# A change to a kernel

A Trainium2 kernel in raw Bass. Each change is traced through the code before it is run; then its result is given, and at the end why.

## The inputs

From the reference program:

~~~python
D_MODEL = 1024
BATCH = 1
SEQ = 512
DEPTH = 1
HEAD_DIM = 64
A_HEADS = 4
IDX_HEADS = 8
IDX_DIM = 32
DSA_TOPK_MAX = 256
B_HEADS = 4
B_KV_HEADS = 2
WINDOW = 128
C_HEADS = 4
MOBA_BLOCK = 256
MOBA_TOPK = 3
MOBA_Q_CHUNK = 64
D_HEADS = 4
Q_BLOCK = 128
N_BRANCH = 4
BRANCH_WIDTH = 4 * HEAD_DIM
PEER_HEADS = 8
N_KEYS = 128
N_EXPERTS = N_KEYS * N_KEYS
PEER_QDIM = 128
PEER_TOPK = 16
PEER_CHUNK = 128
LN_EPS = 1e-5
NEG_INF = -1e30
DEEPNORM_ALPHA = (2 * DEPTH) ** 0.25
DEEPNORM_BETA = (8 * DEPTH) ** -0.25
IN_WIDTHS = (
    A_HEADS * HEAD_DIM, HEAD_DIM, HEAD_DIM,
    IDX_HEADS * IDX_DIM, IDX_DIM, IDX_HEADS,
    B_HEADS * HEAD_DIM, B_KV_HEADS * HEAD_DIM, B_KV_HEADS * HEAD_DIM,
    C_HEADS * HEAD_DIM, C_HEADS * HEAD_DIM, C_HEADS * HEAD_DIM,
    D_HEADS * HEAD_DIM, D_HEADS * HEAD_DIM, D_HEADS * HEAD_DIM,
    N_BRANCH * D_MODEL,
)
IN_COLS = sum(IN_WIDTHS)
V_COLUMN_GROUPS = (2, 8, 11, 14)
kernel_name = 'hybrid_dsa_swa_moba_stickbreak_peer'
def setup_inputs(seed: int = 0) -> dict:
    key = jax.random.key(seed)
    ks = jax.random.split(key, 13)
    nrm = lambda k, shape: jax.random.normal(k, shape, jnp.float32)
    x = nrm(ks[0], (BATCH, SEQ, D_MODEL))
    bounds = np.concatenate([[0], np.cumsum(IN_WIDTHS)])
    col_scale = np.ones((IN_COLS,), np.float32)
    for gi in V_COLUMN_GROUPS:
        col_scale[bounds[gi]:bounds[gi + 1]] = DEEPNORM_BETA
    w_in = nrm(ks[1], (DEPTH, D_MODEL, IN_COLS)) * (D_MODEL ** -0.5) * jnp.asarray(col_scale)
    w_branch = nrm(ks[2], (DEPTH, N_BRANCH, BRANCH_WIDTH, D_MODEL)) * (BRANCH_WIDTH ** -0.5 * DEEPNORM_BETA)
    w_out = nrm(ks[3], (DEPTH, D_MODEL, D_MODEL)) * (D_MODEL ** -0.5 * DEEPNORM_BETA)
    attn_sinks = 0.5 * nrm(ks[4], (DEPTH, B_HEADS))
    ln1_g = 1.0 + 0.02 * nrm(ks[5], (DEPTH, D_MODEL))
    ln1_b = 0.02 * nrm(ks[6], (DEPTH, D_MODEL))
    peer_wq = nrm(ks[7], (DEPTH, D_MODEL, PEER_HEADS * PEER_QDIM)) * (D_MODEL ** -0.5)
    peer_subkeys = nrm(ks[8], (DEPTH, PEER_HEADS, 2, N_KEYS, PEER_QDIM // 2)) * ((PEER_QDIM // 2) ** -0.5)
    peer_u = nrm(ks[9], (DEPTH, N_EXPERTS, D_MODEL)) * (D_MODEL ** -0.5 * DEEPNORM_BETA)
    peer_v = nrm(ks[10], (DEPTH, N_EXPERTS, D_MODEL)) * ((PEER_HEADS * PEER_TOPK) ** -0.5 * DEEPNORM_BETA)
    ln2_g = 1.0 + 0.02 * nrm(ks[11], (DEPTH, D_MODEL))
    ln2_b = 0.02 * nrm(ks[12], (DEPTH, D_MODEL))
    return {'x': x, 'w_in': w_in, 'w_branch': w_branch, 'w_out': w_out, 'attn_sinks': attn_sinks,
            'ln1_g': ln1_g, 'ln1_b': ln1_b, 'peer_wq': peer_wq, 'peer_subkeys': peer_subkeys,
            'peer_u': peer_u, 'peer_v': peer_v, 'ln2_g': ln2_g, 'ln2_b': ln2_b}
def setup_inputs(seed=0):
    import zlib
    import numpy as np
    out = dict(_drawn_inputs(seed))
    spreads = {}
    factors = {'attn_sinks': 8.0,
     'ln1_g': 2.697,
     'ln1_b': 2.731,
     'peer_wq': 4.89,
     'peer_subkeys': 4.872,
     'peer_u': 5.183,
     'peer_v': 4.875,
     'ln2_g': 2.827,
     'ln2_b': 2.887}
    for name, (base, spread) in spreads.items():
        noise = np.random.default_rng([zlib.crc32(name.encode()), seed]).standard_normal(out[name].shape)
        drawn = base * np.exp(spread * noise) if base else spread * noise
        out[name] = jnp.asarray(drawn.astype(out[name].dtype))
    for name, factor in factors.items():
        out[name] = (out[name] * factor).astype(out[name].dtype)
    return out
~~~

## The kernel

This version passes the check below. Parts that the changes do not touch are left out, as marked.

~~~python
import concourse.bass as bass
from concourse import mybir
F32 = mybir.dt.float32
F32R = mybir.dt.float32r
U32 = mybir.dt.uint32
ALU = mybir.AluOpType
ACT = mybir.ActivationFunctionType
P = 128
S = 512
NT = S // P
DM = 1024
KC = DM // P
# ... lines 13 to 20 left out
ALPHA = 2.0 ** 0.25
EPS = 1e-5
# ... lines 23 to 31 left out
U_OUT = N_ATT + N_MERGE
U_WQ = U_OUT + KC
U_EXP = U_WQ + KC
# ... lines 35 to 50 left out
GATE_GROUP, GELU_GROUP = 16, 4
# ... lines 52 to 104 left out
def peer_block(nc, xT, x_rows, w_units, u_units, v_rows, u_rows, sinks, ln1_g, ln1_b, subk, ln2_g, ln2_b,
# ... lines 106 to 109 left out
    raw = at("raw", 0, [P, RAW, DM])
    w_hi = at("w_hi", 16, [P, RAW, DM], F32R)
    w_lo = at("w_lo", 32, [P, RAW, DM], F32R)
# ... lines 113 to 116 left out
    v_tok = at("v_tok", R + 24, [P, 6, NT, P])
# ... lines 118 to 122 left out
    bias = ls[0]
# ... lines 124 to 140 left out
    stats = small[:, 56:104].rearrange("p (t a s) -> p t a s", t=4, a=2)
    mean_var = small[:, 104:112].rearrange("p (t s) -> p t s", t=4)
    var_eps = small[:, 112:116]
    stdev = small[:, 116:120]
    rstd = small[:, 120:124]
    newton = small[:, 124:128]
    y_hi = [at(f"y_hi{g}", R + kb, [P, S], F32R) for g, kb in enumerate((32, 34, 0, 2, 4, 6, 8, 10))]
    y_lo = [at(f"y_lo{g}", R + kb, [P, S], F32R) for g, kb in enumerate((12, 14, 18, 20, 22, 26, 28, 30))]
    x_tok = at("x_tok", R + 68, [P, NT, DM])
# ... lines 150 to 153 left out
    wq_hi = at("wq_hi", R + 36, [P, RAW, DM], F32R)
    wq_lo = at("wq_lo", R + 52, [P, RAW, DM], F32R)
    ln_g = at("ln_g", R + 0, [P, DM])
    ln_b = at("ln_b", R + 4, [P, DM])
# ... lines 158 to 162 left out
    sub = at("sub", R + 36, [P, NT, 2 * EH * NK])
# ... lines 164 to 184 left out
    u_got = [at(f"u_got{i}", R + kb, [P, DM]) for i, kb in enumerate((36, 40, 116, 44, 48))]
    v_got = [at(f"v_got{i}", R + 84 + 4 * i, [P, DM]) for i in range(V_SLOTS)]
    own = [at(f"own{i}", R + 108 + 4 * i, [P, DM]) for i in range(2)]
# ... lines 188 to 192 left out
    ln2_gt = at("ln2_gt", 72, [P, DM])
    ln2_bt = at("ln2_bt", 76, [P, DM])
    ps = nc.alloc_psum_tensor("ps", [P, 8, S], F32)
    def sem(name):
        return nc.alloc_semaphore(name)
    const_in, kidx_in, xtok_in, ln_in, sk_in, ln2_in, out_done = (sem(n) for n in (
        "const_in", "kidx_in", "xtok_in", "ln_in", "sk_in", "ln2_in", "out_done"))
    x_in = [sem(f"x_in{i}") for i in range(4)]
    raw_in = [sem(f"raw_in{i}") for i in range(RAW)]
    hi_done, lo_done, unit_done, bank_read = (sem(n) for n in ("hi_done", "lo_done", "unit_done", "bank_read"))
    x_hi, x_lo, consts, const_step, dve_step = (sem(n) for n in (
        "x_hi", "x_lo", "consts", "const_step", "dve_step"))
    score_full, relu_done, idx_added = (sem(n) for n in ("score_full", "relu_done", "idx_added"))
    item_scores, item_read, t_full, t_read_act, t_read_dve, vt_full, vt_read = (sem(n) for n in (
        "item_scores", "item_read", "t_full", "t_read_act", "t_read_dve", "vt_full", "vt_read"))
    nbias_set, exp_done, sink_exp, rinv_set, probs_set = (sem(n) for n in (
        "nbias_set", "exp_done", "sink_exp", "rinv_set", "probs_set"))
    abs_set, stick_exp, stick_ln, softplus_set, weight_exp = (sem(n) for n in (
        "abs_set", "stick_exp", "stick_ln", "softplus_set", "weight_exp"))
    pv_done, y_set = sem("pv_done"), sem("y_set")
    y_hi_set, y_lo_set, sig_kept, branch_full, prod_set, merge_step, m_hi_set, m_set = (sem(n) for n in (
        "y_hi_set", "y_lo_set", "sig_kept", "branch_full", "prod_set", "merge_step", "m_hi_set", "m_set"))
    mix_full, norm1_set = sem("mix_full"), sem("norm1_set")
    ffn_full, norm2_set, scaled2_set, last_set = (sem(n) for n in ("ffn_full", "norm2_set", "scaled2_set", "last_set"))
    var_set, std_set, h_set, hT_full, hT_hi, hT_lo = (sem(n) for n in (
        "var_set", "std_set", "h_set", "hT_full", "hT_hi", "hT_lo"))
    sk_zero, sk_hi_set, sk_lo_set, q_hi_set, q_lo_set, sub_full, sub_set = (sem(n) for n in (
        "sk_zero", "sk_hi_set", "sk_lo_set", "q_hi_set", "q_lo_set", "sub_full", "sub_set"))
    lo_pool, lo_dve = sem("lo_pool"), sem("lo_dve")
    gelu_out = [sem(f"gelu_out{i}") for i in range(2)]
    route_step, gexp_in, gexp_done, pick_set, pickT_full, pickT_set = (sem(n) for n in (
        "route_step", "gexp_in", "gexp_done", "pick_set", "pickT_full", "pickT_set"))
    match_set, right_act, right_dve, gate_full, gate_read = (sem(n) for n in (
        "match_set", "right_act", "right_dve", "gate_full", "gate_read"))
    stage_out = [sem(f"stage_out{i}") for i in range(2)]
    eid_set, dot_done, own_gelu, fma_done, own_x = (sem(n) for n in (
        "eid_set", "dot_done", "own_gelu", "fma_done", "own_x"))
    u_in = [sem(f"u_in{i}") for i in range(U_SLOTS)]
    v_in = [sem(f"v_in{i}") for i in range(V_SLOTS)]
    gate_back = [sem(f"gate_back{i}") for i in range(2)]
    gelu_back = [sem(f"gelu_back{i}") for i in range(2)]
    gh_set, gh_hi_set, gh_lo_set, var2_set, std2_set, out_set, shift_set, last_full = (sem(n) for n in (
        "gh_set", "gh_hi_set", "gh_lo_set", "var2_set", "std2_set", "out_set", "shift_set", "last_full"))
    def wait_lo(engine, n):
        if n < U_EXP + LO_AHEAD:
            engine.wait_ge(lo_done, n + 1)
        else:
            first = U_EXP + LO_AHEAD
            if n < first + P:
                engine.wait_ge(lo_pool, n - first + 1)
            else:
                engine.wait_ge(lo_dve, n - first - P + 1)
    def hi_of(n):
        return (wq_hi if U_WQ <= n < U_WQ + RAW else w_hi)[:, n % RAW, :]
    def lo_of(n):
        return (wq_lo if U_WQ <= n < U_WQ + RAW else w_lo)[:, n % RAW, :]
    def pair_slot(p):
        return Y_SLOT[HEADS[2 * p][0]] + p % 2
# ... lines 251 to 256 left out
    with nc.Block() as block:
        @block.sync
        def _(sp):
# ... lines 260 to 269 left out
            for n in range(RAW, U_OUT):
                load_unit(n, w_units[n])
                if n == U_OUT - 6:
                    sp.wait_ge(y_lo_set, 8)
                    sp.dma_start(x_tok[:], x_rows.rearrange("(t p) d -> p t d", p=P)).then_inc(xtok_in, 16)
            for n in range(U_OUT, U_OUT + 4):
                load_unit(n, w_units[n])
            sp.wait_ge(unit_done, U_OUT)
            sp.dma_start(ln_g[:], ln1_g.to_broadcast([P, DM])).then_inc(ln_in, 16)
            sp.dma_start(ln_b[:], ln1_b.to_broadcast([P, DM])).then_inc(ln_in, 16)
            sp.wait_ge(sk_zero, 1)
            for half in range(2):
                sp.dma_start(sk_raw[HD * half:HD * half + HD, :, NK * half:NK * half + NK],
                             subk[half]).then_inc(sk_in, 16)
            for n in range(U_OUT + 4, U_EXP):
                load_unit(n, w_units[n])
            def load_gates(g, part):
                if g >= 2:
                    sp.wait_ge(gh_set, GATE_GROUP * (g - 1))
                slot = g % 2
                if g == 0:
                    half = GATE_GROUP // 2
                    first = (P - KEPT, 0)[part]
                    sp.dma_start(gate_in[slot][:, :, half * part:half * part + half, :],
                                 gate_d[:, :, first:first + half, :].rearrange("b p j t -> p b j t"))\
# ... lines 295 to 300 left out
            def load_gelu(m):
                sp.wait_ge(gh_set, GELU_GROUP * (m - 1))
# ... lines 303 to 316 left out
            for j in range(P):
                load_unit(U_VAL + j, v_rows[:, (j - KEPT) % P, :])
                if j == 5:
                    sp.wait_ge(unit_done, U_VAL)
                    sp.dma_start(ln2_gt[:], ln2_g.to_broadcast([P, DM])).then_inc(ln2_in, 16)
                    sp.dma_start(ln2_bt[:], ln2_b.to_broadcast([P, DM])).then_inc(ln2_in, 16)
# ... lines 323 to 327 left out
            for t in range(NT):
                if t < NT - 1:
                    sp.wait_ge(out_set, t + 1)
                    sp.dma_start(out[t * P:(t + 1) * P, :], x_tok[:, t, :]).then_inc(out_done, 16)
            for a in range(2):
                cols = slice(S * a, S * a + S)
                sp.wait_ge(last_set, a + 1)
                sp.dma_start(out[(NT - 1) * P:NT * P, cols], x_tok[:, NT - 1, cols]).then_inc(out_done, 16)
            sp.wait_ge(out_done, 16 * (NT + 1))
        @block.gpsimd
        def _(pool):
            step = [0]
            def link(ins):
                step[0] += 1
                ins.then_inc(const_step, 1)
                pool.wait_ge(const_step, step[0])
            def select(t, op, fill, base, pattern, mult):
                link(pool.affine_select(out=t, in_=t, compare_op=op, fill=fill, base=base, pattern=pattern,
                                        channel_multiplier=mult))
            def split_lo(n, in_loop=0):
                pool.wait_ge(hi_done, in_loop + n + 1)
                pool.tensor_tensor(lo_of(n), raw[:, n % RAW, :], hi_of(n).bitcast(F32),
                                   ALU.subtract).then_inc(lo_done, 1)
            def times_g(t, g_tile, norm_sem, done):
                pool.wait_ge(norm_sem, t + 1)
                pool.tensor_tensor(x_tok[:, t, :], x_tok[:, t, :], g_tile[:], ALU.mult).then_inc(done, 1)
# ... lines 354 to 375 left out
            for n in range(4, U_EXP + LO_AHEAD):
                if n == U_WQ + RAW:
                    pool.wait_ge(sk_hi_set, 1)
                    pool.tensor_tensor(sk_lo[:], sk_raw[:], sk_hi[:].bitcast(F32), ALU.subtract)\
                        .then_inc(sk_lo_set, 1)
                if n == U_OUT + 4:
                    pool.wait_ge(unit_done, U_OUT)
                    pool.memset(sk_raw[:], 0.0).then_inc(sk_zero, 1)
                split_lo(n)
            def expert_lo(k):
                n = U_EXP + k + LO_AHEAD
                pool.wait_ge(hi_done, n + 1)
                pool.tensor_tensor(w_lo[:, n % RAW, :], raw[:, n % RAW, :], w_hi[:, n % RAW, :].bitcast(F32),
                                   ALU.subtract).then_inc(lo_pool, 1)
            def get_u(e):
                if e >= U_SLOTS:
                    pool.wait_ge(dot_done, e - U_SLOTS + 1)
                elif e == 3:
# ... lines 394 to 421 left out
            for t in range(NT - 1):
                times_g(t, ln2_gt, norm2_set, scaled2_set)
                pool.wait_ge(scaled2_set, t + 1)
                pool.tensor_tensor(x_tok[:, t, :], x_tok[:, t, :], ln2_bt[:], ALU.add).then_inc(out_set, 1)
        @block.scalar
        def _(act):
            def split_hi(n):
                act.wait_ge(raw_in[n % RAW], 16 * (n // RAW + 1))
                if U_WQ <= n < U_WQ + RAW:
                    act.wait_ge(prod_set, 4 * KC)
                elif U_WQ + RAW <= n < U_EXP:
                    act.wait_ge(unit_done, n - 2 * RAW + 1)
                elif n >= RAW:
                    act.wait_ge(unit_done, n - RAW + 1)
                act.activation(hi_of(n), raw[:, n % RAW, :], ACT.Copy).then_inc(hi_done, 1)
            def projected(n):
                kind, k = UNITS[n]
                act.wait_ge(unit_done, n + 1)
                act.activation(projT[:, k, :] if kind == "proj" else gates[:, k, :], ps[:, n % 2, :], ACT.Copy)\
                    .then_inc(bank_read, 1)
            def v_to_tokens(n):
                act.wait_ge(vt_full, V_ORDER.index(n) + 1)
                act.activation(v_tok[:, V_UNITS[n][1]], ps[:, n % 2, :].rearrange("p (t c) -> p t c", t=NT),
                               ACT.Copy).then_inc(vt_read, 1)
            def relu_scores(first):
                for s in range(first, first + 4):
# ... lines 448 to 451 left out
                    act.activation(tmp[:, s % 2, :n], index_bank(s)[:, :n], ACT.Relu, scale=IDX_SCALE)\
                        .then_inc(relu_done, 1)
            def exponents(s):
                kind, i, n = kind_of(s), s % 4, keys_of(kind_of(s), s % 4)[1]
                if kind != "D":
                    act.wait_ge(nbias_set, soft_item(s) + 1)
                    for ab in range(2):
                        act.activation(row[s % 2][:, ab, :n], row[s % 2][:, ab, :n], ACT.Exp, scale=SCALE,
                                       bias=nbias[:, ab, i:i + 1], accum_out=rsum[:, ab, i:i + 1]).then_inc(exp_done, 1)
                    if kind == "B":
                        for ab in range(2):
                            h = HEADS[2 * (s // 4) + ab][1]
                            act.activation(esink[:, ab, i:i + 1], sink_t[:, h:h + 1], ACT.Exp,
                                           bias=nbias[:, ab, i:i + 1]).then_inc(sink_exp, 1)
                    act.wait_ge(rinv_set, soft_item(s) + 1)
                    for ab in range(2):
                        act.activation(row[s % 2][:, ab, :n], row[s % 2][:, ab, :n], ACT.Copy,
                                       scale=rinv[:, ab, i:i + 1]).then_inc(probs_set, 1)
                else:
# ... lines 471 to 475 left out
                    act.activation(ls[s % 2][:, :, :n], ls[s % 2][:, :, :n], ACT.Exp, scale=-SCALE).then_inc(stick_exp, 1)
                    act.wait_ge(stick_exp, s - 8 + 1)
                    act.activation(ls[s % 2][:, :, :n], ls[s % 2][:, :, :n], ACT.Ln, bias=1.0).then_inc(stick_ln, 1)
# ... lines 479 to 533 left out
            for k, (kind, c) in enumerate(MERGE):
# ... lines 535 to 539 left out
                if kind == "gate":
                    act.wait_ge(unit_done, n + 1)
# ... lines 542 to 544 left out
                elif c + 1 < NH:
# ... lines 546 to 548 left out
            for n in range(U_OUT, U_WQ - HI_AHEAD):
# ... lines 550 to 553 left out
            def root(t, var_sem, std_sem):
                act.wait_ge(var_sem, t + 1)
                act.activation(stdev[:, t:t + 1], var_eps[:, t:t + 1], ACT.Sqrt).then_inc(std_sem, 1)
# ... lines 557 to 561 left out
            for k in range(RAW):
                split_hi(U_WQ + k)
# ... lines 564 to 568 left out
            split_hi(U_WQ + 4)
            split_hi(U_WQ + 5)
# ... lines 571 to 573 left out
            split_hi(U_WQ + 6)
            split_hi(U_WQ + 7)
            for h in range(EH):
                n = U_WQ + h
                if n + HI_AHEAD >= U_EXP:
                    split_hi(n + HI_AHEAD)
                act.wait_ge(unit_done, n + 1)
# ... lines 581 to 585 left out
            def gelu_of(j):
                act.wait_ge(unit_done, U_EXP + j + 1)
# ... lines 588 to 600 left out
            def scale_match(q):
# ... lines 602 to 604 left out
                for t in range(4):
                    tok = slice(4 * quad + t, 4 * quad + t + 1)
                    ins = act.activation(right[:, s, t, :], match[:, s, t, :], ACT.Copy, scale=g_T[:, tok])
# ... lines 608 to 628 left out
            for b in range(1, NT):
# ... lines 630 to 646 left out
            def finish_norm(t):
                root(t, var2_set, std2_set)
                act.wait_ge(shift_set, t + 1)
                act.activation(x_tok[:, t, :], x_tok[:, t, :], ACT.Identity, scale=rstd[:, t:t + 1],
                               bias=newton[:, t:t + 1]).then_inc(norm2_set, 1)
            def gh_high(j):
                act.wait_ge(gh_set, j + 1)
                if j >= 4:
                    act.wait_ge(unit_done, U_VAL + j - 3)
                act.activation(gh_hi[:, j % 4, :], gh[:, j % 2, :], ACT.Copy).then_inc(gh_hi_set, 1)
# ... lines 657 to 660 left out
                    take_gates(N_QUAD - 1)
                if j >= P - 3:
                    gh_high(j - (P - 3))
            act.wait_ge(dot_done, P)
            act.activation(h_own[:], h_own[:], ACT.Gelu).then_inc(own_gelu, 1)
            for j in range(P):
                if U_VAL + j + HI_AHEAD < U_END:
                    split_hi(U_VAL + j + HI_AHEAD)
                if j + 3 < P:
                    gh_high(j + 3)
                if j == FMA_END + 1:
                    finish_norm(0)
# ... lines 673 to 683 stand in the diff
            def link(ins):
                step[0] += 1
                ins.then_inc(dve_step, 1)
                dve.wait_ge(dve_step, step[0])
            for c in range(0, KC, 2):
                dve.wait_ge(x_hi, c // 2 + 1)
                dve.tensor_tensor(tok_lo[:, c:c + 2, :], x_raw[:, c:c + 2, :], tok_hi[:, c:c + 2, :].bitcast(F32),
                                  ALU.subtract).then_inc(x_lo, 1)
            dve.wait_ge(const_in, 16)
            link(dve.tensor_scalar(sink8, sink_t, 1.0 / SCALE, None, ALU.mult))
            dve.wait_ge(consts, 1)
            link(dve.tensor_copy(dist_a[:, 0:P], dist[:, S - P:S]))
            dve.wait_ge(vt_read, 1)
            for s in range(3 * IH):
# ... lines 698 to 702 left out
                if h == 0:
                    ins = dve.tensor_scalar(acc, tmp[:, s % 2, :n], w, None, ALU.mult)
                else:
                    ins = dve.scalar_tensor_tensor(acc, tmp[:, s % 2, :n], w, acc, ALU.mult, ALU.add)
                ins.then_inc(idx_added, 1)
                dve.wait_ge(idx_added, s + 1)
                if h == IH - 1:
                    link(dve.tensor_tensor(dist_a[:, o + n - P:o + n], dist_a[:, o + n - P:o + n], unseen[:], ALU.add))
            def choose_keys(r):
# ... lines 712 to 716 left out
                if r % (TOPK // 8) == TOPK // 8 - 1:
                    link(dve.tensor_scalar(left_over, left_over, 0.5 * (TAKEN + UNSEEN), BIG, ALU.is_gt, ALU.mult))
                    link(dve.tensor_tensor(left_over, left_over, dist[:, S - n:S], ALU.add))
            def scores(s):
                kind, i, p = kind_of(s), s % 4, s // 4
                n = keys_of(kind, i)[1]
                if kind != "D":
                    if i == 0 or kind == "A":
# ... lines 725 to 727 left out
                        for ab in range(2):
                            slope = SLOPE[kind][HEADS[2 * p + ab][1]]
                            ins = dve.tensor_scalar(bias[:, ab, :src.shape[1]], src, -slope / SCALE, None, ALU.mult)
# ... lines 731 to 735 left out
                    for ab in range(2):
                        ins = dve.tensor_tensor_reduce(
                            out=row[s % 2][:, ab, :n], in0=ps[:, 2 + ab, :n], in1=bias[:, ab, width - n:width], scale=1.0,
                            scalar=-3.0e38, op0=ALU.add, op1=ALU.max, accum_out=mx[:, ab, i:i + 1])
                    ins.then_inc(item_read, 1)
                    dve.wait_ge(item_read, s + 1)
                    if kind == "B":
                        for ab in range(2):
                            h = HEADS[2 * p + ab][1]
                            ins = dve.tensor_scalar(nbias[:, ab, i:i + 1], mx[:, ab, i:i + 1], sink8[:, h:h + 1], -SCALE,
                                                    ALU.max, ALU.mult)
                    else:
                        ins = dve.tensor_scalar(nbias[:, :, i], mx[:, :, i], -SCALE, None, ALU.mult)
                    ins.then_inc(nbias_set, 1)
                else:
                    dve.wait_ge(abs_set, s - 8 + 1)
                    dve.tensor_scalar(tmp[:, :, :n], ps[:, 2:4, :n], SCALE, None, ALU.mult).then_inc(item_read, 1)
                    dve.wait_ge(item_read, s + 1)
            def scores_end(s):
                kind, i = kind_of(s), s % 4
                n = keys_of(kind, i)[1]
                if kind != "D":
                    dve.wait_ge(exp_done, 2 * (soft_item(s) + 1))
                    if kind == "B":
                        dve.wait_ge(sink_exp, 2 * (s - 16 + 1))
                        link(dve.tensor_tensor(rsum[:, :, i], rsum[:, :, i], esink[:, :, i], ALU.add))
                    dve.reciprocal(rinv[:, :, i], rsum[:, :, i]).then_inc(rinv_set, 1)
                else:
                    last = slice(i * P, (i + 1) * P)
# ... lines 765 to 767 left out
                    link(dve.scalar_tensor_tensor(softplus[:, :, :n], tmp[:, :, :n], 0.0, logs[:, :, :n],
                                                  ALU.max, ALU.add))
                    dve.tensor_tensor(softplus[:, :, last], softplus[:, :, last],
                                      seen[:].unsqueeze(1).to_broadcast([P, 2, P]), ALU.mult).then_inc(softplus_set, 1)
                    link(dve.scalar_tensor_tensor(logs[:, :, :n], tmp[:, :, :n], 0.0, logs[:, :, :n],
                                                  ALU.min, ALU.subtract))
                    link(dve.tensor_tensor(logs[:, :, last], logs[:, :, last],
                                           hide[:].unsqueeze(1).to_broadcast([P, 2, P]), ALU.add))
            def weights(s):
# ... lines 777 to 781 left out
                dve.tensor_tensor(colw[s % 2][:, :, :n], ps[:, 4:6, :n], ls[s % 2][:, :, :n], ALU.add)\
# ... lines 783 to 786 left out
            def y_low(p, y_):
                dve.wait_ge(y_hi_set, p + 1)
                dve.tensor_tensor(y_lo[pair_slot(p)][:], y_, y_hi[pair_slot(p)][:].bitcast(F32), ALU.subtract)\
# ... lines 790 to 807 left out
            def gated(c, k):
# ... lines 809 to 811 left out
                else:
                    dve.wait_ge(unit_done, N_ATT + MERGE.index(("branch", c)) + 1)
# ... lines 814 to 818 left out
                dve.tensor_tensor(to, branch_bank(c, n), gates[:, (4 * c + n) % 16, :], ALU.mult).then_inc(prod_set, 1)
            def merged_low(c):
                dve.wait_ge(m_hi_set, c + 1)
                dve.tensor_tensor(m_lo[:, c, :], merged(c), m_hi[:, c, :].bitcast(F32), ALU.subtract).then_inc(m_set, 1)
            for c in range(KC):
                if c >= NH:
                    merged_low(c - 1)
                gated(c, 0)
                gated(c, 1)
                if 0 < c < NH:
                    merged_low(c - 1)
                dve.wait_ge(prod_set, 4 * c + 2)
                dve.tensor_tensor(branch_bank(c, 3), branch_bank(c, 3), prod[2][:], ALU.add).then_inc(merge_step, 1)
                gated(c, 2)
                gated(c, 3)
                dve.wait_ge(prod_set, 4 * c + 4)
                dve.tensor_tensor(prod[1][:], branch_bank(c, 0), prod[1][:], ALU.add).then_inc(merge_step, 1)
# ... lines 836 to 878 stand in the diff
                                  ps[:, 2 * t:2 * t + 2, :].rearrange("p a (c q) -> p (a c) q", c=4),
                                  tok_hi[:, :, t * P:(t + 1) * P].bitcast(F32), ALU.subtract).then_inc(hT_lo, 1)
            def add_sum(t):
                z = x_tok[:, t, :]
# ... lines 883 to 900 stand in the diff
                dve.wait_ge(q_hi_set, h + 1)
                dve.tensor_tensor(q_lo[:, h, :], ps[:, h, :], q_hi[:, h, :].bitcast(F32), ALU.subtract)\
                    .then_inc(q_lo_set, 1)
            n_step = [0]
            def settled(ins):
                n_step[0] += 1
                ins.then_inc(route_step, 1)
                dve.wait_ge(route_step, n_step[0])
            def value_lo(k):
                n = U_VAL + k + LO_AHEAD
                dve.wait_ge(hi_done, n + 1)
                dve.tensor_tensor(w_lo[:, n % RAW, :], raw[:, n % RAW, :], w_hi[:, n % RAW, :].bitcast(F32),
                                  ALU.subtract).then_inc(lo_dve, 1)
            def dot(e):
                dve.wait_ge(u_in[e % U_SLOTS], 16 * (e // U_SLOTS + 1))
                dve.tensor_tensor_reduce(
                    out=u_got[e % U_SLOTS][:], in0=u_got[e % U_SLOTS][:], in1=ps[:, 6:8, :].rearrange("p a n -> p (a n)"), scale=1.0, scalar=0.0,
                    op0=ALU.mult, op1=ALU.add, accum_out=h_own[:, e:e + 1]).then_inc(dot_done, 1)
            def fma(e):
                dve.wait_ge(v_in[e % V_SLOTS], 16 * (e // V_SLOTS + 1))
                if e < 2:
                    dve.tensor_scalar(own[e][:], v_got[e % V_SLOTS][:], w_own[:, e:e + 1], None, ALU.mult)\
                        .then_inc(fma_done, 1)
                else:
                    dve.wait_ge(fma_done, e - 1)
                    dve.scalar_tensor_tensor(own[e % 2][:], v_got[e % V_SLOTS][:], w_own[:, e:e + 1], own[e % 2][:],
                                             ALU.mult, ALU.add).then_inc(fma_done, 1)
            def route(b, dots_here=lambda: None):
# ... lines 929 to 949 left out
                dve.tensor_tensor(cand[:, :, 0:2, :].rearrange("p h a c -> p h (a c)"),
                                  s1[:, :, 0:1].to_broadcast([P, EH, EK]), s2, ALU.add)
                dve.tensor_tensor(cand[:, :, 2:9, :], s1[:, :, 1:8].unsqueeze(3).to_broadcast([P, EH, 7, 8]),
                                  s2[:, :, 0:8].unsqueeze(2).to_broadcast([P, EH, 7, 8]), ALU.add)
                settled(dve.tensor_tensor(cand[:, :, 9, :], s1[:, :, 8:16], s2[:, :, 0:1].to_broadcast([P, EH, 8]),
                                          ALU.add))
# ... lines 956 to 969 left out
                dve.tensor_tensor(pick[:, 2, :].rearrange("p (h k) -> p h k", h=EH), c_top[:],
                                  c_top[:, :, 0:1].to_broadcast([P, EH, EK]), ALU.subtract).then_inc(gexp_in, 1)
# ... lines 972 to 978 left out
                dve.scalar_tensor_tensor(c_last[:], c_line[:], 9.0, c_eight[:], ALU.is_equal, ALU.mult)
                dve.scalar_tensor_tensor(c_second[:], c_line[:], 1.0, c_eight[:], ALU.is_equal, ALU.mult)
                settled(dve.scalar_tensor_tensor(c_other[:], c_line[:], 9.0, c_low[:], ALU.is_lt, ALU.mult))
                dve.scalar_tensor_tensor(c_row[:], c_line[:], -1.0, c_last[:], ALU.add, ALU.max)
# ... lines 983 to 985 left out
                elif b > 1:
                    dve.wait_ge(gate_read, 32 * (b - 1))
                hot = ps[:, 2:6, :].rearrange("p a (k c) -> p (a k) c", c=EK)
                for p, rank in ((0, c_row), (1, c_col)):
# ... lines 990 to 993 left out
                    settled(dve.tensor_tensor(by_head, by_head,
                                              i_top[:, :, p, :].unsqueeze(2).to_broadcast([P, EH, EK, EK]), ALU.mult))
                    settled(dve.tensor_reduce(pick[:, p, :], hot, mybir.AxisListType.X, ALU.add))
                    dots_here()
                if b == 0:
                    dve.scalar_tensor_tensor(eid[:], pick[:, 0, :], float(NK), pick[:, 1, :], ALU.mult, ALU.add)\
# ... lines 1000 to 1002 left out
                settled(dve.tensor_reduce(g_sum[:, 0, :], g, mybir.AxisListType.X, ALU.add))
                settled(dve.reciprocal(g_sum[:, 1, :], g_sum[:, 0, :]))
                to = g_own if b == 0 else pick[:, 2, :]
                dve.tensor_tensor(to[:].rearrange("p (h k) -> p h k", h=EH), g,
                                  g_sum[:, 1, :].unsqueeze(2).to_broadcast([P, EH, EK]), ALU.mult)\
# ... lines 1008 to 1013 left out
            def mark(q):
# ... lines 1015 to 1022 left out
                if right_by(q)[0] == "dve":
                    dve.wait_ge(match_set, q + 1)
                    dve.tensor_tensor(right[:, s, :, :], match[:, s, :, :], gate, ALU.mult).then_inc(right_dve, 1)
            def times_gelu(j):
                g, m = j // GATE_GROUP, j // GELU_GROUP
                if j >= 2:
                    dve.wait_ge(gh_lo_set, j - 1)
# ... lines 1030 to 1033 left out
                elif j % GELU_GROUP == 0:
                    dve.wait_ge(gelu_back[m % 2], 16 * (m // 2))
                dve.tensor_tensor(gh[:, j % 2, :].rearrange("p (b t) -> p b t", b=NB),
                                  gate_in[g % 2][:, :, j % GATE_GROUP, :],
                                  gelu_in[m % 2][:, j % GELU_GROUP, :].rearrange("p (b t) -> p b t", b=NB), ALU.mult)\
                    .then_inc(gh_set, 1)
            def gh_low(j):
                dve.wait_ge(gh_hi_set, j + 1)
                dve.tensor_tensor(gh_lo[:, j % 4, :], gh[:, j % 2, :], gh_hi[:, j % 4, :].bitcast(F32),
                                  ALU.subtract).then_inc(gh_lo_set, 1)
            def add_ffn(t):
                if t == 0:
                    z = x_tok[:, 0, :]
# ... lines 1047 to 1064 stand in the diff
                    dot(dots[0])
                    dots[0] += 1
            def fmas_to(n):
                while fmas[0] < min(n, P):
                    if fmas[0] == 0:
                        dve.wait_ge(own_gelu, 1)
                        settled(dve.tensor_tensor(w_own[:], g_own[:], h_own[:], ALU.mult))
                    fma(fmas[0])
                    fmas[0] += 1
            dve.wait_ge(q_lo_set, EH)
            dve.tensor_copy(ps[:, 6:8, :].rearrange("p a n -> p (a n)"), x_tok[:, 0, :]).then_inc(own_x, 1)
            route(0)
            dve.wait_ge(own_x, 1)
            for b in range(1, NT):
# ... lines 1079 to 1091 left out
                dots_to(dots_by(j))
                if j >= P - 2:
                    gh_low(j - (P - 2))
            for j in range(P):
                if j + LO_AHEAD < P:
                    value_lo(j)
                if j + 3 < P:
                    times_gelu(j + 3)
                if j >= FMA_START:
                    fmas_to(P * (j - FMA_START + 1) // (FMA_END - FMA_START))
                if j + 2 < P:
                    gh_low(j + 2)
                if j == FMA_END + 1:
# ... lines 1105 to 1118 stand in the diff
                pe.matmul(out_, l_hi, r_hi, start=start, stop=False)
                pe.matmul(out_, l_hi, r_lo, start=False, stop=False)
                return pe.matmul(out_, l_lo, r_hi, start=False, stop=stop)
            def project(n, bank):
                wait_lo(pe, n)
                s = n % RAW
                tokens = slice(P, S) if n >= U_EXP else slice(0, S)
                to = ps[:, bank, 0:DT] if n >= U_EXP else ps[:, bank, :]
                for c in range(KC):
                    cols = slice(c * P, (c + 1) * P)
                    last = three(to, w_hi[:, s, cols], w_lo[:, s, cols], tok_hi[:, c, tokens], tok_lo[:, c, tokens],
                                 c == 0, c == KC - 1)
                last.then_inc(unit_done, 1)
# ... lines 1132 to 1139 left out
            def v_to_tokens(n):
                pe.wait_ge(bank_read, n + 1)
                for t in range(NT):
# ... lines 1143 to 1145 left out
            def index_scores(first):
                pe.wait_ge(kidx_in, 4 * 16)
                for s in range(first, first + 4):
                    t, h = s // IH + 1, s % IH
                    rows = slice(ID * (h % 4), ID * (h % 4) + ID)
# ... lines 1151 to 1154 left out
            def scores(s):
                kind, i, p = kind_of(s), s % 4, s // 4
                tile_ = slice(i * P, (i + 1) * P)
# ... lines 1158 to 1165 left out
                for kt in range(i + 1 if kind == "D" else 1):
                    for ab in range(2):
                        rows = slice(HD * ab, HD * ab + HD)
# ... lines 1169 to 1181 left out
            def weights(s):
# ... lines 1183 to 1193 left out
                else:
                    pe.wait_ge(probs_set, 2 * (soft_item(s) + 1))
                    for ab in range(2):
                        for j in range(keys_of(kind, i)[1] // P):
                            block_ = slice(j * P, (j + 1) * P)
# ... lines 1199 to 1218 left out
            def branch(c, b):
# ... lines 1220 to 1224 left out
                elif c == 0:
                    pe.wait_ge(item_read, N_ITEM)
                elif c == 1 and b in (2, 3):
                    wait_t_read(N_ITEM - 1)
                elif c == 1 and b == 1:
                    pe.wait_ge(y_set, 7)
                elif c == 1:
                    pe.wait_ge(y_lo_set, 8)
                else:
# ... lines 1234 to 1236 left out
                    elif b == 0:
# ... lines 1238 to 1240 left out
                for c2 in range(2):
                    g = 2 * b + c2
                    cols = slice(g * P, (g + 1) * P)
                    last = three(branch_bank(c, b), w_hi[:, n % RAW, cols], w_lo[:, n % RAW, cols],
                                 y_hi[g][:], y_lo[g][:], c2 == 0, c2 == 1)
                last.then_inc(unit_done if b == 0 else branch_full, 1)
            def first_unit():
                pe.wait_ge(hi_done, 1)
                for c in range(KC):
                    if c % 2 == 0:
                        pe.wait_ge(x_hi, c // 2 + 1)
                    cols = slice(c * P, (c + 1) * P)
                    pe.matmul(ps[:, 0, :], w_hi[:, 0, cols], tok_hi[:, c, :], start=c == 0, stop=False)
# ... lines 1254 to 1262 left out
                last.then_inc(unit_done, 1)
# ... lines 1264 to 1275 left out
            def fill_to(count):
                while filled[0] < count:
# ... lines 1278 to 1282 left out
                    cols = slice(c * P, (c + 1) * P)
                    last = three(ps[:, n % 2, :], w_hi[:, n % RAW, cols], w_lo[:, n % RAW, cols],
                                 tok_hi[:, c, :], tok_lo[:, c, :], c == 0, c == KC - 1)
                    filled[0] += 1
                    if c == KC - 1:
                        last.then_inc(unit_done, 1)
# ... lines 1289 to 1306 left out
            for k, (kind, c) in enumerate(MERGE):
                n = N_ATT + k
                if kind == "gate":
# ... lines 1310 to 1312 left out
                    elif late == 1:
# ... lines 1314 to 1319 left out
            def add_tile(n, t, l_hi, l_lo, start, stop, column):
                s = n % RAW
                tile_ = slice(column * P, (column + 1) * P)
# ... lines 1323 to 1329 left out
            def last_halves(first, t, operands, column):
                tile_ = slice(column * P, (column + 1) * P)
                for a in range(2):
                    o, cols = ps[:, 2 * t + a, :], slice(a * S, a * S + S)
                    for k in range(RAW):
                        s, (l_hi, l_lo) = (first + k) % RAW, operands(k)
                        last = three(o, l_hi[:, tile_], l_lo[:, tile_], w_hi[:, s, cols], w_lo[:, s, cols],
                                     False, k == RAW - 1)
                    last.then_inc(last_full, 1)
            def last_units(first, tiles, ready, operands, full, between, before=0):
                for t in tiles:
                    for k in range(RAW):
# ... lines 1342 to 1346 left out
                        if t == NT - 1:
                            last.then_inc(unit_done, 1)
                        between(t, k)
                    if t < NT - 1:
                        last.then_inc(full, 1)
            def transpose_h(t):
                pe.wait_ge(h_set, t + 1)
                for c in range(KC):
                    last = pe.transpose(ps[:, 2 * t + c // 4, (c % 4) * P:(c % 4 + 1) * P],
                                        x_tok[:, t, c * P:(c + 1) * P], ident[:])
                last.then_inc(hT_full, 1)
            def project_half(n, bank, half):
                if half == 0:
                    pe.wait_ge(lo_done, n + 1)
                tokens = slice(half * S // 2, (half + 1) * S // 2)
                for c in range(KC):
                    cols = slice(c * P, (c + 1) * P)
                    last = three(ps[:, bank, tokens], hi_of(n)[:, cols], lo_of(n)[:, cols],
                                 tok_hi[:, c, tokens], tok_lo[:, c, tokens], c == 0, c == KC - 1)
                if half == 1:
                    last.then_inc(unit_done, 1)
            pe.wait_ge(bank_read, N_ATT + 16)
            for c in range(RAW):
                pe.wait_ge(lo_done, U_OUT + c + 1)
                pe.wait_ge(m_set, c + 1)
                for t in ((0, 3, 1, 2) if c == 0 else range(NT)):
# ... lines 1373 to 1377 left out
                last.then_inc(unit_done, 1)
            last_units(U_OUT + RAW, range(NT), lambda k: pe.wait_ge(m_set, RAW + k + 1),
                       lambda k: (m_hi[:, RAW + k, :], m_lo[:, RAW + k, :]), mix_full,
                       lambda t, k: transpose_h(t - 2) if (t, k) in ((2, 2), (3, 0)) else None)
            pe.wait_ge(hT_lo, 2)
            for k in range(RAW):
                project_half(U_WQ + k, k, 0)
                if k in (1, 2):
                    transpose_h(k + 1)
            pe.wait_ge(hT_lo, NT)
            for k in range(RAW):
                project_half(U_WQ + k, k, 1)
            for h in range(RAW, EH):
                project(U_WQ + h, h)
# ... lines 1392 to 1395 left out
            for f in range(16):
# ... lines 1397 to 1399 left out
                for a in range(2):
                    h = 2 * (f % 4) + a
                    tile_ = slice(t * P, (t + 1) * P)
# ... lines 1403 to 1427 left out
            for b in range(1, NT):
# ... lines 1429 to 1437 left out
            def value_unit(j):
                n = U_VAL + j
                wait_lo(pe, n)
                pe.wait_ge(gh_lo_set, j + 1)
                for t in range(1, NT):
                    last = add_tile(n, t, gh_hi[:, j % 4, :], gh_lo[:, j % 4, :], j == 0, False, t - 1)
                last.then_inc(unit_done, 1)
# ... lines 1445 to 1447 left out
            last_units(U_END - RAW, range(1, NT - 1), lambda k: pe.wait_ge(gh_lo_set, P - RAW + k + 1),
                       lambda k: (gh_hi[:, k, :], gh_lo[:, k, :]), ffn_full, lambda t, k: None, 1)
            last_halves(U_END - RAW, NT - 1, lambda k: (gh_hi[:, k, :], gh_lo[:, k, :]), NT - 2)
def _unit(w):
    return w.reshape(KC, P, P).transpose(1, 0, 2).reshape(P, DM)
def kernel(x, w_in, w_branch, w_out, attn_sinks, ln1_g, ln1_b, peer_wq, peer_subkeys,
# ... lines 1454 to 1461 left out
    widths = [256, 64, 64, 256, 32, 8, 256, 128, 128, 256, 256, 256, 256, 256, 256, 4 * DM]
# ... lines 1463 to 1467 left out
    gate = [w["g"][:, (g % 4) * DM + (g // 4) * P:(g % 4) * DM + (g // 4) * P + P] for g in range(32)]
    qb = w["qb"].reshape(DM, 2, 2, HD).transpose(0, 2, 1, 3).reshape(DM, 256)
# ... lines 1470 to 1473 left out
    by_pair[1] = by_pair[1].reshape(2, 2, HD, DM).transpose(1, 0, 2, 3).reshape(2 * P, DM)
# ... lines 1475 to 1477 left out
    for kind, c in MERGE:
        if kind == "gate":
            units.append(_unit(gate[c]))
        else:
            b = by_pair[:, :, c * P:(c + 1) * P].reshape(8, P, P)
            units.append(b.transpose(1, 0, 2).reshape(P, DM))
    units += list(a["w_out"][0].reshape(KC, P, DM))
    units += [_unit(a["wq"][0][:, h * P:(h + 1) * P]) for h in range(EH)]
    rows = a["x"].reshape(S, DM)
    arrays = {
# ... lines 1488 to 1490 left out
        "u_units": a["u"][0].reshape(P, P, KC, P).transpose(1, 3, 2, 0).reshape(P, P, DM),
        "v_rows": a["v"][0].reshape(P, P, DM),
        "u_rows": a["u"][0],
        "sinks": a["sinks"].reshape(1, NH),
        "ln1_g": a["ln1_g"].reshape(1, DM), "ln1_b": a["ln1_b"].reshape(1, DM),
        "subk": a["subk"][0].transpose(1, 3, 0, 2),
        "ln2_g": a["ln2_g"].reshape(1, DM), "ln2_b": a["ln2_b"].reshape(1, DM),
# ... lines 1498 to 1503 left out
    args.append(nc.dram_tensor("out", (S, DM), F32, kind="ExternalOutput").ap())
    peer_block(nc, *args)
    r = run_bass_kernel_spmd(nc, [arrays], core_ids=[0])
    return r.results[0]["out"].reshape(1, S, DM)
~~~

## The check

Each version is built for the chip and then run in the instruction-level simulator with its race detector on. The run must end, and the outputs must be finite and agree with the reference within bounds. A version can fail by a data race, a semaphore race, a deadlock, NaN or inf, wrong values, a read of memory that it has not written, or a refusal by the build. The simulator fills memory that was never written with NaN and refuses most reads of bytes that still belong to an earlier tile. The race detector takes semaphore waits and drains, with what follows from them, as order. Queue order serves between TensorE's matmuls and transposes, except in the row-tile case below; on another engine it does not order a compute instruction's write after an earlier compute instruction's read, whatever the distance. It also counts as data races, when nothing orders them, two engines on one PSUM bank and 32-partition quadrant, reads included; two matmuls from different row tiles of one tiling mode into one bank and quadrant; and two Pool instructions in which different Q7 cores both read or both write the same 16 partitions, the cores being counted from each operand's start partition. A wait on an engine's compute instruction covers its earlier compute instructions. Most reads of SBUF or PSUM bytes last written under another tensor's name are refused, padding included.

## Change 1, to the kernel above

~~~diff
--- before.py
+++ after.py
@@ -673,11 +673,6 @@
             for t in range(1, NT - 1):
                 finish_norm(t)
             root(NT - 1, var2_set, std2_set)
-            act.wait_ge(shift_set, NT)
-            for a in range(2):
-                half = x_tok[:, NT - 1, S * a:S * a + S]
-                act.activation(half, half, ACT.Identity, scale=rstd[:, NT - 1:NT], bias=newton[:, NT - 1:NT])\
-                    .then_inc(norm2_set, 1)
         @block.vector
         def _(dve):
             step = [0]
@@ -836,43 +831,48 @@
                 dve.wait_ge(merge_step, 3 * c + 2)
                 dve.tensor_tensor(merged(c), branch_bank(c, 3), prod[1][:], ALU.add).then_inc(merge_step, 1)
             merged_low(KC - 1)
-            def norm(t, add, var_sem, std_sem, done, meanwhile=lambda: None, on_act=False):
-                z, one = x_tok[:, t, :], slice(t, t + 1)
-                add(t)
-                if not (on_act and t == NT - 1):
-                    dve.bn_stats(stats[:, t, 0], x_tok[:, t, 0:S])
-                    link(dve.bn_stats(stats[:, t, 1], x_tok[:, t, S:DM]))
-                link(dve.bn_aggr(mean_var[:, t], stats[:, t]))
-                dve.tensor_scalar(var_eps[:, one], mean_var[:, t, 1:2], EPS, None, ALU.add).then_inc(var_sem, 1)
-                meanwhile()
-                dve.wait_ge(std_sem, t + 1)
+            def newton_root(t):
+                one = slice(t, t + 1)
                 link(dve.reciprocal(rstd[:, one], stdev[:, one]))
                 link(dve.tensor_scalar(newton[:, one], var_eps[:, one], rstd[:, one], rstd[:, one], ALU.mult, ALU.mult))
                 link(dve.tensor_scalar(newton[:, one], newton[:, one], -0.5, 1.5, ALU.mult, ALU.add))
                 link(dve.tensor_scalar(rstd[:, one], rstd[:, one], newton[:, one], None, ALU.mult))
-                if on_act:
-                    dve.tensor_scalar(newton[:, one], mean_var[:, t, 0:1], rstd[:, one], -1.0, ALU.mult, ALU.mult)\
-                        .then_inc(shift_set, 1)
-                    return
-                dve.tensor_scalar(z, z, mean_var[:, t, 0:1], rstd[:, one], ALU.subtract, ALU.mult).then_inc(done, 1)
-                if t == NT - 1:
-                    dve.wait_ge(done, t + 1)
-            def norm_affine(t, meanwhile=lambda: None):
-                z, one = x_tok[:, t, :], slice(t, t + 1)
-                add_mix(t)
-                dve.bn_stats(stats[:, t, 0], x_tok[:, t, 0:S])
-                link(dve.bn_stats(stats[:, t, 1], x_tok[:, t, S:DM]))
+            def norm_first(t, meanwhile=lambda: None):
+                one, z = slice(t, t + 1), ps[:, 2 * t:2 * t + 2, :].rearrange("p a n -> p (a n)")
+                if t < NT - 1:
+                    dve.wait_ge(mix_full, t + 1)
+                else:
+                    dve.wait_ge(unit_done, U_WQ)
+                link(dve.scalar_tensor_tensor(z, x_tok[:, t, :], ALPHA, z, ALU.mult, ALU.add))
+                dve.bn_stats(stats[:, t, 0], ps[:, 2 * t, :])
+                link(dve.bn_stats(stats[:, t, 1], ps[:, 2 * t + 1, :]))
                 link(dve.bn_aggr(mean_var[:, t], stats[:, t]))
                 dve.tensor_scalar(var_eps[:, one], mean_var[:, t, 1:2], EPS, None, ALU.add).then_inc(var_set, 1)
                 dve.scalar_tensor_tensor(z, z, mean_var[:, t, 0:1], ln_g[:], ALU.subtract, ALU.mult).then_inc(norm1_set, 1)
                 meanwhile()
                 dve.wait_ge(std_set, t + 1)
-                link(dve.reciprocal(rstd[:, one], stdev[:, one]))
-                link(dve.tensor_scalar(newton[:, one], var_eps[:, one], rstd[:, one], rstd[:, one], ALU.mult, ALU.mult))
-                link(dve.tensor_scalar(newton[:, one], newton[:, one], -0.5, 1.5, ALU.mult, ALU.add))
-                link(dve.tensor_scalar(rstd[:, one], rstd[:, one], newton[:, one], None, ALU.mult))
+                newton_root(t)
                 dve.wait_ge(norm1_set, t + 1)
-                dve.scalar_tensor_tensor(z, z, rstd[:, one], ln_b[:], ALU.mult, ALU.add).then_inc(h_set, 1)
+                dve.scalar_tensor_tensor(x_tok[:, t, :], z, rstd[:, one], ln_b[:], ALU.mult, ALU.add).then_inc(h_set, 1)
+            def norm_last():
+                t = NT - 1
+                one = slice(t, t + 1)
+                for a in range(2):
+                    cols, z = slice(S * a, S * a + S), ps[:, 2 * t + a, :]
+                    dve.wait_ge(last_full, a + 1)
+                    link(dve.scalar_tensor_tensor(z, x_tok[:, t, cols], ALPHA, z, ALU.mult, ALU.add))
+                    link(dve.bn_stats(stats[:, t, a], z))
+                link(dve.bn_aggr(mean_var[:, t], stats[:, t]))
+                dve.tensor_scalar(var_eps[:, one], mean_var[:, t, 1:2], EPS, None, ALU.add).then_inc(var2_set, 1)
+                z = ps[:, 2 * t:2 * t + 2, :].rearrange("p a n -> p (a n)")
+                dve.scalar_tensor_tensor(z, z, mean_var[:, t, 0:1], ln2_gt[:], ALU.subtract, ALU.mult).then_inc(norm2_set, 1)
+                dve.wait_ge(std2_set, t + 1)
+                newton_root(t)
+                dve.wait_ge(norm2_set, t + 1)
+                for a in range(2):
+                    cols = slice(S * a, S * a + S)
+                    dve.scalar_tensor_tensor(x_tok[:, t, cols], ps[:, 2 * t + a, :], rstd[:, one], ln2_bt[:, cols],
+                                             ALU.mult, ALU.add).then_inc(last_set, 1)
             def hT_low(t):
                 dve.wait_ge(hT_hi, t + 1)
                 dve.tensor_tensor(tok_lo[:, :, t * P:(t + 1) * P],
@@ -883,18 +883,12 @@
                 link(dve.scalar_tensor_tensor(
                     z.rearrange("p (a n) -> p a n", a=2), z.rearrange("p (a n) -> p a n", a=2), ALPHA,
                     ps[:, 2 * t:2 * t + 2, :], ALU.mult, ALU.add))
-            def add_mix(t):
-                if t < NT - 1:
-                    dve.wait_ge(mix_full, t + 1)
-                else:
-                    dve.wait_ge(unit_done, U_WQ)
-                add_sum(t)
             dve.wait_ge(xtok_in, 16)
             dve.wait_ge(ln_in, 32)
-            norm_affine(0)
-            norm_affine(1)
-            norm_affine(2, lambda: (hT_low(0), hT_low(1)))
-            norm_affine(3)
+            norm_first(0)
+            norm_first(1)
+            norm_first(2, lambda: (hT_low(0), hT_low(1)))
+            norm_first(3)
             hT_low(2)
             hT_low(3)
             for h in range(EH):
@@ -1047,18 +1041,20 @@
                     dve.wait_ge(fma_done, P)
                     link(dve.scalar_tensor_tensor(z, z, ALPHA, own[0][:], ALU.mult, ALU.add))
                     link(dve.tensor_tensor(z, z, own[1][:], ALU.add))
-                elif t < NT - 1:
+                else:
                     dve.wait_ge(ffn_full, t)
                     add_sum(t)
-                else:
-                    for a in range(2):
-                        half = x_tok[:, t, S * a:S * a + S]
-                        dve.wait_ge(last_full, a + 1)
-                        link(dve.scalar_tensor_tensor(half, half, ALPHA, ps[:, 2 * t + a, :], ALU.mult, ALU.add))
-                        link(dve.bn_stats(stats[:, t, a], half))
-            ffn = (add_ffn, var2_set, std2_set, norm2_set)
             def settle_tile(t):
-                norm(t, *ffn, on_act=True)
+                z, one = x_tok[:, t, :], slice(t, t + 1)
+                add_ffn(t)
+                dve.bn_stats(stats[:, t, 0], z[:, 0:S])
+                link(dve.bn_stats(stats[:, t, 1], z[:, S:DM]))
+                link(dve.bn_aggr(mean_var[:, t], stats[:, t]))
+                dve.tensor_scalar(var_eps[:, one], mean_var[:, t, 1:2], EPS, None, ALU.add).then_inc(var2_set, 1)
+                dve.wait_ge(std2_set, t + 1)
+                newton_root(t)
+                dve.tensor_scalar(newton[:, one], mean_var[:, t, 0:1], rstd[:, one], -1.0, ALU.mult, ALU.mult)\
+                    .then_inc(shift_set, 1)
             dots, fmas = [0], [0]
             def dots_to(n):
                 while dots[0] < min(n, P):
@@ -1105,14 +1101,9 @@
                     dve.wait_ge(ln2_in, 32)
                     settle_tile(0)
             fmas_to(P)
-            for t in range(1, NT):
+            for t in range(1, NT - 1):
                 settle_tile(t)
-            for a in range(2):
-                cols = slice(S * a, S * a + S)
-                half = x_tok[:, NT - 1, cols]
-                dve.wait_ge(norm2_set, NT + a)
-                link(dve.tensor_tensor(half, half, ln2_gt[:, cols], ALU.mult))
-                dve.tensor_tensor(half, half, ln2_bt[:, cols], ALU.add).then_inc(last_set, 1)
+            norm_last()
         @block.tensor
         def _(pe):
             def three(out_, l_hi, l_lo, r_hi, r_lo, start, stop):
~~~

### Trace

1. The hunks, in order.
 - Scalar tail: removes `act.wait_ge(shift_set, NT)` and the two half-tile activations on `x_tok[:, 3]`, which made `norm2_set` increments 4 and 5. `root(3)` stays.
 - Vector helpers: `norm` and `norm_affine` go. `newton_root`, `norm_first` (z in PSUM banks 2t and 2t+1, result to `x_tok`) and `norm_last` (banks 6 and 7, with `last_full`, `var2_set`, `std2_set`, `norm2_set`, `last_set`) come.
 - `add_mix` goes, and four calls become `norm_first`.
 - `add_ffn` loses its last-tile branch; `settle_tile` is written out with a `shift_set` increment.
 - Vector tail: `settle_tile` runs for t = 1, 2, then `norm_last()`. The two waits on `norm2_set` at NT and NT+1 go.

2. `norm_first`, arrival of the operands. For t = 0 `mix_full` is 1, for t = 2 it is 3, and for t = 3 `unit_done` reaches U_WQ. These follow the last matmul into banks 2t and 2t+1, since `last_units` finishes all k for a tile before its increment. While DVE writes banks 0 and 1, PE works on banks 2 and 3. `x_tok` is covered by `xtok_in` 16, and `ln_g`, `ln_b` by `ln_in` 32. Operand legality: each `scalar_tensor_tensor` has one PSUM tensor and one SBUF tensor, so the limit of one PSUM tensor input per VectorE instruction is kept (the Trainium skill, "PSUM — Partial Sum Buffer"). The PSUM writes are fp32. All inputs start at partition 0.

3. `norm_first`, order inside DVE. The sum into z is linked before the `bn_stats` reads. The second `bn_stats` is linked and covers the first. `bn_aggr` is linked before `var_eps` and before the centred product. That product increments `norm1_set` to t+1. Does the final read of z see it? `dve.wait_ge(norm1_set, t + 1)` stands directly before, with values 1 to 4 and all increments from DVE. `rstd` is linked inside `newton_root`, and `stdev` is covered by `std_set`. Closed.

4. Does PE overwrite z too soon? `transpose_h(t)` writes banks 2t and 2t+1 after `pe.wait_ge(h_set, t + 1)`, and `h_set` is incremented by the final DVE instruction, which is the last reader of z. `h_set` also covers the `x_tok[:, t]` that the transpose reads. At (2,2) PE transposes tile 0 into banks 0 and 1 while DVE may be on banks 2 and 3. At (3,0) it transposes tile 1 after `h_set` 2.

5. Does the meanwhile in `norm_first(2)` deadlock? `hT_low(0)` and `hT_low(1)` need transposes 0 and 1, which need only `h_set` 1 and 2. Meanwhile z of tile 2 rests in banks 4 and 5. `project_half` writes banks 0 to 3 after `hT_lo` 2. At k = 1 `transpose_h(2)` waits for `h_set` 3, and at k = 2 `transpose_h(3)` for 4. No cycle, and no write to banks 4 to 7 before their release.

6. `add_ffn` and `settle_tile`. For t = 0 the sum from `own` is unchanged. For t = 1 and 2, `ffn_full` reaches 1 and 2, and `add_sum` is linked. The statistics read `z[:, 0:S]` and `z[:, S:DM]`. `shift_set` rises to 1, 2, 3, and the remaining scalar waits are for t = 0, 1, 2. The removed `shift_set` wait at 4 leaves together with its increment.

7. `norm_last`, data. At a = 0 `last_full` 1 releases bank 6 while PE fills bank 7, a different bank. At a = 1 bank 7 is released. Sums and statistics are linked. `ln2_in` 32 was awaited before `settle_tile(0)`. The product over both banks is followed by `norm2_set` and a wait before the last pass. Pool touches only tiles 0 to 2, and the output DMAs wait for `last_set` 1 and 2. The arithmetic is (z − mean)·g·rstd + b, the same function as before.

8. `norm_last`, waits. `root(3)` waits for `var2_set` 4, made by tiles 0, 1, 2 and `norm_last`, and gives `std2_set` 4. The final `dve.wait_ge(norm2_set, t + 1)` is a wait for 4: three increments from ScalarE, one from DVE. The total is exactly 4, so the wait ends and requires them all. No deadlock.

9. `norm2_set` now has two incrementing engines: `finish_norm(0..2)` on ScalarE and the product on DVE. Before the change ScalarE made all five. The other waiter is Pool: `pool.wait_ge(norm_sem, t + 1)` in `times_g` with `norm2_set`, for t = 0, 1, 2, values 1, 2, 3. Can the DVE increment stand in for one of ScalarE's? DVE in `settle_tile(2)` waits for `std2_set` 3, which `root(2)` makes after `finish_norm(1)`'s activation on the same queue; a wait on a compute instruction covers that engine's earlier compute instructions. So increments 1 and 2 precede DVE's, and Pool's waits at 1 and 2 are sound.

10. The third. ScalarE's activation for tile 2 waits for `shift_set` 3, made at the end of `settle_tile(2)`. After that increment DVE goes straight to `norm_last`. Its waits before the `norm2_set` increment are `last_full` 1 and 2, made by PE matmuls after `gh_lo_set`, and its own links. None follows from `finish_norm(2)`'s activation. The wait that would cover it, `dve.wait_ge(std2_set, t + 1)` at 4, through `root(3)` after the activation, stands after the product that increments `norm2_set`. The order is `var2_set` up, product with `norm2_set` up, then the `std2_set` wait.

11. Consequence by hand: `norm2_set` is 2, tile 2's activation is in flight and DVE's product completes. The value is 3, and Pool's `times_g(2)` may pass and multiply `x_tok[:, 2]` while ScalarE still reads or writes it. The engines are independent processors joined only by semaphores (the Trainium skill, "Trainium Architecture — The Big Picture"). Does timing excuse it? DVE has two sums, two statistics passes and a product against one 1024-element activation, so ScalarE will probably win and values would come out right. But between these engines the detector takes waits and drains, with what follows from them, as order, not timing, and Pool's wait for 3 can be met by either engine's increment.

12. Weighing. PSUM use in `norm_first` and `norm_last`, operand rules, counts and arithmetic close. The fault is the shared `norm2_set`: the unordered DVE increment can meet Pool's wait for 3. It is structural and present on every schedule as a semaphore race. The data race on `x_tok[:, 2]` is only its consequence. The forecast is a failure reported as a semaphore race on `norm2_set`.

Verdict before the run: it fails with a semaphore race (chance of passing: 5 in 100).

### Result

The version failed with a semaphore race.

~~~text
SemaphoreRace: DVE (I-9337) increments semaphore 157:norm2_set from 3 to 4 and is not ordered after Pool (I-2523)'s wait for it >= 3, which can be met by Activation (I-5823) (incremented it to 3) and also by this update: on hardware the wait may pass after either.
~~~

## Trying a fix

Steps 9 to 12 found it: DVE (I-9337) is the `ln2_gt` product in `norm_last`, raising 157:norm2_set from 3 to 4, unordered after Pool (I-2523)'s wait for 3 in `times_g(2)`. Activation (I-5823) should alone meet that wait. DVE's product needs a count that only DVE raises.

~~~diff
--- before.py
+++ after.py
@@ -866,8 +866,8 @@
                 dve.tensor_scalar(var_eps[:, one], mean_var[:, t, 1:2], EPS, None, ALU.add).then_inc(var2_set, 1)
                 z = ps[:, 2 * t:2 * t + 2, :].rearrange("p a n -> p (a n)")
-                dve.scalar_tensor_tensor(z, z, mean_var[:, t, 0:1], ln2_gt[:], ALU.subtract, ALU.mult).then_inc(norm2_set, 1)
+                dve.scalar_tensor_tensor(z, z, mean_var[:, t, 0:1], ln2_gt[:], ALU.subtract, ALU.mult).then_inc(norm1_set, 1)
                 dve.wait_ge(std2_set, t + 1)
                 newton_root(t)
-                dve.wait_ge(norm2_set, t + 1)
+                dve.wait_ge(norm1_set, NT + 1)
                 for a in range(2):
                     cols = slice(S * a, S * a + S)
~~~

`norm2_set` keeps three ScalarE increments, which meet Pool's waits for 1 to 3. `norm1_set` stands at 4 after `norm_first(3)`, so the product makes 5 and the wait for `NT + 1` covers it before the last pass. The printed waits on `norm1_set` are DVE's own and lie earlier. DVE loses only an order after `finish_norm(2)`, which touches tile 2. The risk is a left-out use of `norm1_set` or a second hidden fault. Chance of passing: 92 in 100.

The patched version passed the check.

The pass bears out the cause as a check result; the patched version was not run on a chip. It cures the fault: `norm2_set` keeps ScalarE's three increments. The product and the overlap before `std2_set` stay. "DVE loses only an order after `finish_norm(2)`" is false: the `std2_set` wait for 4, through `root(3)` behind that activation, still gives that order. No other printed place shows the slip; for a use of `norm1_set` in the left-out lines the patch rests on the pass.

## Why change 1 failed

For a wait for at least a count, an increment that the wait did not count is safe when it is ordered after the wait, or after the increments that the wait counted. It races when it is ordered after neither and can meet the wait in place of one that was counted.

Before the change ScalarE made all five increments, so its own order kept the later ones behind those that Pool's waits counted.

On a chip the engines are joined only by semaphores, so Pool could multiply `x_tok[:, 2]` before the activation ended. Two sums, two statistics passes and a product on DVE stand against one activation, so a wrong value looks unlikely. Not run.

The trace in hindsight. Steps 10 and 11 decided it and hold: the first found that the DVE increment does not follow `finish_norm(2)`'s activation, the second carried this to Pool's wait for 3. The counts agree with the code: three ScalarE increments plus one from DVE make 4, and the old kernel had three plus two.

The result reports nothing against the PSUM use, operands and counts closed in steps 2 to 8. The patched version keeps those lines, apart from the semaphore of the product's increment and step 8's wait for 4, so its pass clears the rest within the check. Step 9's closing of the waits for 1 and 2 agrees with a report about the wait for 3. Step 11's timing estimate was not run.

To carry over. When work moves to another engine and keeps incrementing the old semaphore, list every waiter on it, and check that each lower wait, or the old engine's increments that meet it, is ordered before the new engine's increment. A correct final total does not show this.
